# A change to a kernel

A Trainium2 kernel in Tile. Each change is traced through the code before it is run; then its result is given, and at the end why.

## The inputs

From the reference program:

~~~python
D_MODEL = 2048
BATCH = 1
SEQ = 256
DEPTH = 2
N_MIXERS = 2
N_HGRN_LAYERS = (DEPTH + N_MIXERS - 1) // N_MIXERS
N_NSA_LAYERS = DEPTH // N_MIXERS
RMS_EPS = 1e-6
HGRN_HEAD_DIM = 128
HGRN_HEADS = D_MODEL // HGRN_HEAD_DIM
HGRN_WIDTH = HGRN_HEADS * HGRN_HEAD_DIM
HGRN_CHUNK = 64
NSA_HEAD_DIM = 128
NSA_HEADS = D_MODEL // NSA_HEAD_DIM
NSA_KV_GROUPS = 4
NSA_HPG = NSA_HEADS // NSA_KV_GROUPS
NSA_WIDTH = NSA_HEADS * NSA_HEAD_DIM
NSA_KV_WIDTH = NSA_KV_GROUPS * NSA_HEAD_DIM
N_BRANCH = 3
CMP_BLOCK = 32
CMP_STRIDE = 16
SEL_BLOCK = 64
N_SELECT = 16
WINDOW = 512
PHI_HIDDEN = 128
Q_BLOCK = 32
NSA_PROJ_SIZES = (NSA_WIDTH,) + (NSA_KV_WIDTH,) * 6 + (NSA_HEADS * N_BRANCH, NSA_WIDTH)
NSA_PROJ = sum(NSA_PROJ_SIZES)
NUM_BUCKETS = 32
MAX_DISTANCE = 128
NEG_INF = -1e30
FORCE_SCORE = 1e9
kernel_name = "hybrid_hgrn2_nsa_interleaved"
_first_inputs = setup_inputs
_narrow_inputs = setup_inputs
~~~

The reference program's inputs, by name, type and shape:

~~~text
x: float32 [1, 256, 2048]
norm_gains: float32 [2, 2048]
final_gain: float32 [2048]
rel_bias: float32 [32, 16]
hgrn_lb: float32 [3, 2048]
hgrn_w_in: float32 [1, 2048, 8192]
hgrn_head_gain: float32 [1, 128]
hgrn_w_out: float32 [1, 2048, 2048]
nsa_w_in: float32 [1, 2048, 7216]
nsa_pe_k: float32 [1, 32, 128]
nsa_pe_v: float32 [1, 32, 128]
nsa_phi_k_w1: float32 [1, 4096, 128]
nsa_phi_k_b1: float32 [1, 128]
nsa_phi_k_w2: float32 [1, 128, 128]
nsa_phi_v_w1: float32 [1, 4096, 128]
nsa_phi_v_b1: float32 [1, 128]
nsa_phi_v_w2: float32 [1, 128, 128]
nsa_w_out: float32 [1, 2048, 2048]
~~~

## The kernel

This version passes the check below. Parts that the changes do not touch are left out, as marked.

~~~python
from contextlib import ExitStack
import concourse.bass as bass
import concourse.tile as tile
from concourse import mybir
from concourse._compat import with_exitstack
from concourse.masks import make_identity
F32 = mybir.dt.float32
F32R = mybir.dt.float32r
I32 = mybir.dt.int32
U32 = mybir.dt.uint32
AF = mybir.ActivationFunctionType
ALU = mybir.AluOpType
AX = mybir.AxisListType
P = 128
D = 2048
S = 256
KT = D // P
NH = 16
HD = 128
G = 4
EPS = 1e-6
NEG = -1e30
PIECE = 1024
RAW_BUFS = 6
SPLIT_BUFS = 4
LOAD_AHEAD = 8
SPLIT_AHEAD = 4
BIAS_BUFS = 2
SILU_SLOT = (2, 1, 2, 0)
CMP_BLOCK = 32
CMP_STRIDE = 16
NCMP = (S - CMP_BLOCK) // CMP_STRIDE + 1
QSCALE = HD ** -0.5
BUCKETS = 32
T5_LO = [0, 1, 2, 3, 4, 5, 6, 7, 8, 9, 10, 11, 12, 13, 14, 15]
T5_LO += [min(n for n in range(16, 129) if n ** 16 >= 16 ** 16 * 8 ** k) for k in range(16)]
C_Q, C_KC, C_VC, C_KS, C_VS, C_KW, C_VW, C_GATE, C_Z = 0, 2048, 2560, 3072, 3584, 4096, 4608, 5120, 5168
@with_exitstack
def kernel_body(ctx: ExitStack, tc: tile.TileContext, x, norm_gains, final_gain, rel_bias,
# ... lines 40 to 44 left out
    w_in1, w_out1, w_in2, w_out2 = hgrn_w_in[0], hgrn_w_out[0], nsa_w_in[0], nsa_w_out[0]
    const = ctx.enter_context(tc.tile_pool(name="const", bufs=1))
    dram = ctx.enter_context(tc.tile_pool(name="dram", bufs=1, space=bass.MemoryType.DRAM))
    raws = ctx.enter_context(tc.tile_pool(name="raws", bufs=RAW_BUFS))
    splits = ctx.enter_context(tc.tile_pool(name="splits", bufs=SPLIT_BUFS))
    psm = ctx.enter_context(tc.tile_pool(name="psm", bufs=4, space=bass.MemoryType.PSUM))
    psa = ctx.enter_context(tc.tile_pool(name="psa", bufs=4, space=bass.MemoryType.PSUM))
    ypool = ctx.enter_context(tc.tile_pool(name="ypool", bufs=1))
    ctx.enter_context(tc.manual_schedule())
    def main_bank():
        return psm.tile([P, 512], F32, tag="main", name="mainps")
    def aux_bank():
        return psa.tile([P, 512], F32, tag="aux", name="auxps")
    gn = const.tile([32, P], F32, name="gn")
    nc.scalar.dma_start(gn, norm_gains.rearrange("a (h d) -> (a h) d", d=P))
    ident = const.tile([P, P], F32, name="ident")
    make_identity(nc, ident)
    nc.scalar.activation(ident[:, 0:1], ident[:, 0:1], AF.Identity)
    mhalf = const.tile([P, 8], F32, name="mhalf")
    nc.gpsimd.memset(mhalf, -0.5)
    def rstd_of(dst, ssq, n):
        nc.gpsimd.tensor_scalar(dst, ssq, 1.0 / n, EPS, op0=ALU.mult, op1=ALU.add)
        nc.gpsimd.tensor_tensor(dst, dst, mhalf[:, :dst.shape[-1]], op=ALU.pow)
    def bcast_rows(dst, scaled, rstd):
        yield
        tp = aux_bank()
        for tt in range(2):
            nc.tensor.transpose(tp[:, tt * P:(tt + 1) * P], rstd[:, tt:tt + 1].to_broadcast([P, P]), ident)
        yield
        nc.vector.tensor_copy(dst, tp[:, :S])
        nc.vector.tensor_scalar(scaled, tp[:, :S], QSCALE, None, op0=ALU.mult)
    plan = []
    loaded, parts = {}, {}
    steps = []
    state = {"load": 0, "hi": 0, "lo": 0}
    def per_piece(ncols):
        return max(1, PIECE // ncols)
    def add_own(load, fn, done=None):
        plan.append((dict(load=load, fn=fn, done=done, before=None), None, bool(done)))
    def add_chunk(w, c0, ncols, kind, src, done=None, before=None, late=False, extra=None, cuts=None):
        n = max(1, PIECE // ncols)
        if cuts is None:
            cuts = [list(range(k, min(k + n, KT))) for k in range(0, KT, n)]
        ch = dict(w=w, c0=c0, n=ncols, kind=kind, src=src, done=done, before=before, late=late)
        for i, kts in enumerate(cuts):
            plan.append((ch, kts, i == len(cuts) - 1))
            for more in (extra or {}).get(i, ()):
                more()
    def emit_load(i):
        ch, kts, _ = plan[i]
        raw = raws.tile([P, PIECE], F32, tag="raw", name="raw")
        if ch is None or "load" in ch:
            (kts if ch is None else ch["load"])(raw)
            return raw
        n = ch["n"]
        nc.sync.dma_start(raw[:, :len(kts) * n].rearrange("p (k c) -> p k c", c=n),
                          ch["w"][kts[0] * P:(kts[-1] + 1) * P, ch["c0"]:ch["c0"] + n]
                          .rearrange("(k p) c -> p k c", p=P))
        return raw
    def emit_hi(i):
        ch, kts, _ = plan[i]
        raw = loaded.pop(i)
        if ch is None:
            return None
        m = PIECE if kts is None else len(kts) * ch["n"]
        hi = splits.tile([P, PIECE], F32R, tag="hi", name="hi")
        nc.scalar.copy(hi[:, :m], raw[:, :m])
        return raw, hi
    def emit_lo(i):
        ch, kts, _ = plan[i]
        if ch is None:
            return
        m = PIECE if kts is None else len(kts) * ch["n"]
        raw, hi = parts[i]
        lo = splits.tile([P, PIECE], F32R, tag="lo", name="lo")
        nc.vector.tensor_sub(lo[:, :m], raw[:, :m], hi[:, :m].bitcast(F32))
        if kts is None:
            parts[i] = hi, lo
            return
        parts[i] = [t[:, :m].rearrange("p (k c) -> p k c", c=ch["n"]) for t in (hi, lo)]
    def mm3(dst, ah, al, bh, bl, first, last):
        for n, (a, b) in enumerate(((ah, bh), (ah, bl), (al, bh))):
            nc.tensor.matmul(dst, a, b, start=first and n == 0, stop=last and n == 2, skip_group_check=True)
    def emit_products(i, between=None):
        ch, kts, last = plan[i]
        if kts is None:
            ch["fn"](*parts.pop(i))
            return
        n = ch["n"]
        ah, al = ch["src"]
        if kts[0] == 0:
            if ch["kind"] == "t":
                ch["ps"] = [main_bank() for _ in range(n // P)]
            elif 2 * n <= 512 and not ch["late"]:
                ps = main_bank()
                ch["ps"] = [ps[:, :n], ps[:, n:2 * n]]
            else:
                ch["ps"] = [main_bank()[:, :n] for _ in range(2)]
            ch["one"] = ch["kind"] == "n" and 2 * n <= 512 and not ch["late"]
            ch["held"] = []
        def feature_major(f, k, hv, lv):
            fs, ps = slice(f * P, (f + 1) * P), ch["ps"][f]
            nc.tensor.matmul(ps, hv[:, fs], xx[:, k].rearrange("p a t -> p (a t)"), start=k == 0, stop=False,
                             skip_group_check=True)
            nc.tensor.matmul(ps[:, S:], lv[:, fs], xh[:, k], start=False, stop=k == KT - 1, skip_group_check=True)
        def token_major(k, hv, lv, tts):
            for tt in tts:
                ts = slice(tt * P, (tt + 1) * P)
                mm3(ch["ps"][tt], ah[:, k, ts], al[:, k, ts], hv, lv, k == 0 and (tt == 0 or not ch["one"]),
                    k == KT - 1)
        hv, lv = parts.pop(i)
        if ch["late"] and kts[0] * n >= PIECE:
            ch["held"] += [(k, hv[:, j], lv[:, j]) for j, k in enumerate(kts)]
            if last:
                for tt in range(2):
                    for k, h, l in ch["held"]:
                        token_major(k, h, l, (tt,))
                    ch["late"](tt, ch["ps"][tt])
            return
        if ch["kind"] == "t":
            for f in range(n // P):
                for j, k in enumerate(kts):
                    feature_major(f, k, hv[:, j], lv[:, j])
                if f == 1 and between:
                    between()
            return
        for j, k in enumerate(kts):
            token_major(k, hv[:, j], lv[:, j], (0, 1))
    def run(gen, delay=0):
        def late():
            for _ in range(2 * delay):
                yield
            yield from gen
        steps.append(late())
    def advance():
        for g in list(steps):
            try:
                next(g)
            except StopIteration:
                steps.remove(g)
    def drain():
        while steps:
            advance()
    def beyond(i, ahead):
        while ahead > 0 and i < len(plan):
            ahead -= plan[i][0] is not None
            i += 1
        return i
    def prefetch(i, ahead):
        n = len(plan)
        while state["hi"] < beyond(i, ahead):
            parts[state["hi"]] = emit_hi(state["hi"])
            state["hi"] += 1
        while state["lo"] < beyond(i, ahead - 1):
            emit_lo(state["lo"])
            state["lo"] += 1
        while state["load"] < min(n, i + LOAD_AHEAD, state["lo"] + RAW_BUFS):
            loaded[state["load"]] = emit_load(state["load"])
            state["load"] += 1
    def start_piece(i):
        while state["hi"] <= min(i, len(plan) - 1):
            j = state["hi"]
            ch, kts, _ = plan[j]
            if ch and ch["before"]:
                ch["before"](kts)
            prefetch(j, 1)
            while state["lo"] <= j:
                emit_lo(state["lo"])
                state["lo"] += 1
            prefetch(j, 0)
    def flush():
        start_piece(2)
        finished = None
        for i, (ch, kts, last) in enumerate(plan):
            starting = ch is not None and ch["before"]
            if ch is not None:
# ... lines 221 to 223 left out
                advance()
            if not starting:
                prefetch(i, SPLIT_AHEAD)
            if ch is None:
                continue
            emit_products(i, (lambda: start_piece(i + 3)) if starting else None)
            if last and ch["done"]:
                finished = lambda ch=ch: ch["done"](ch.get("ps"))
            advance()
    x1_dram = dram.tile([S, D], F32, name="x1_dram")
    brev_dram = dram.tile([P, NH, 384], F32, name="brev_dram")
    ctxs = {n: ExitStack() for n in ("xg", "start")}
    xgp = ctxs["xg"].enter_context(tc.tile_pool(name="xgp", bufs=1))
    xx = xgp.tile([P, KT, 2, S], F32R, name="xx")
    xh, xl = xx[:, :, 0], xx[:, :, 1]
    yh = ypool.tile([P, KT, S], F32R, name="yh")
    yl = ypool.tile([P, KT, S], F32R, name="yl")
    rstd0 = const.tile([P, 2], F32, name="rstd0")
    rstd1 = const.tile([P, 2], F32, name="rstd1")
    rbc = const.tile([P, S], F32, name="rbc")
    rbcq = const.tile([P, S], F32, name="rbcq")
    pcol = const.tile([P, 2, P], F32, name="pcol")
    gcol = const.tile([P, 32], F32, name="gcol")
    lb = const.tile([P, NH], F32, name="lb")
    oml = const.tile([P, NH], F32, name="oml")
    masks = const.tile([P, 6, 32], U32, name="masks")
    rowmask = const.tile([P, 1], F32, name="rowmask")
# ... lines 251 to 253 left out
    hgain = pcol[:, 0, 48:49]
    def gather(ps, outs):
        outs = [o[:, a * S:(a + 1) * S] for o in outs for a in range(2)]
        for p, o in zip(ps, outs):
            nc.scalar.copy(o, p[:, S:])
        for p, o in zip(ps, outs):
            nc.vector.tensor_add(o, p[:, :S], o)
    flat = lambda ap: ap.rearrange("p a t -> p (a t)")
    sp = ctxs["start"].enter_context(tc.tile_pool(name="start", bufs=1))
    xt = sp.tile([P, 2, D], F32, name="xt")
    ssqp = sp.tile([P, 2, 4], F32, name="ssqp")
    ssq = sp.tile([P, 2], F32, name="ssq")
    junk = sp.tile([P, 512], F32, name="junk")
    def load_x(c):
        cs = slice(c * 256, (c + 1) * 256)
        nc.sync.dma_start(xt[:, :, cs], x_rows[:, cs].rearrange("(t p) c -> p t c", p=P))
    def split_x(kts):
        if kts[0] % 2:
            return
# ... lines 273 to 285 left out
    def norm_x():
        for _ in range(3):
            yield
        for c in range(4):
            for tt in range(2):
                nc.scalar.activation(junk, xt[:, tt, c * 512:(c + 1) * 512], AF.Square,
                                     accum_out=ssqp[:, tt, c:c + 1])
                yield
                yield
        nc.vector.reduce_sum(ssq, ssqp, axis=AX.X)
        rstd_of(rstd0, ssq, D)
    prow = sp.tile([P, 2, P], F32, name="prow")
    brev = const.tile([NH, 384], F32, name="brev")
    rb = sp.tile([BUCKETS, NH], F32, name="rb")
    def setup():
        si = sp.tile([P, 32], I32, name="si")
        ti = sp.tile([P, 32], I32, name="ti")
        nc.gpsimd.iota(si, pattern=[[0, 32]], base=0, channel_multiplier=1)
        nc.gpsimd.iota(ti, pattern=[[1, 32]], base=0, channel_multiplier=0)
        pidx = sp.tile([P, 1], F32, name="pidx")
        nc.gpsimd.iota(pidx, pattern=[[0, 1]], base=0, channel_multiplier=1, allow_small_or_imprecise_dtypes=True)
        thr = sp.tile([P, 7, 32], F32, name="thr")
        for l in range(7):
            nc.gpsimd.memset(thr[:, l], float(2 ** l // 2))
        bk = sp.tile([BUCKETS, 256], F32, name="bk")
        for b in range(BUCKETS):
            n0, n1 = T5_LO[b], (T5_LO[b + 1] if b + 1 < BUCKETS else 256)
            nc.gpsimd.memset(bk[:, 256 - n1:256 - n0], float(b))
        nc.gpsimd.memset(brev[:, 256:], NEG)
        for _ in range(6):
            yield
        nc.vector.tensor_scalar(si, si, 31, None, op0=ALU.bitwise_and)
        xi = sp.tile([P, 32], I32, name="xi")
        nc.vector.tensor_tensor(xi, si, ti, op=ALU.bitwise_xor)
        nc.vector.tensor_scalar(rowmask, pidx, float(CMP_BLOCK - 1), None, op0=ALU.is_ge)
        oneh = sp.tile([BUCKETS, 256], F32, name="oneh")
        nc.vector.tensor_scalar(oneh, bk, pidx[:BUCKETS], None, op0=ALU.is_equal)
        gt = sp.tile([P, 32], F32, name="gt")
        nc.vector.tensor_tensor(gt, ti, si, op=ALU.is_ge)
        xf = sp.tile([P, 32], F32, name="xf")
# ... lines 326 to 328 left out
        cg = sp.tile([P, 7, 32], F32, name="cg")
        nc.vector.tensor_tensor(cg, xf[:, None, :].to_broadcast([P, 7, 32]), thr, op=ALU.is_ge)
        nc.vector.tensor_mul(cg, cg, gt[:, None, :].to_broadcast([P, 7, 32]))
        mf = sp.tile([P, 6, 32], F32, name="mf")
# ... lines 333 to 336 left out
        yield
        pp = aux_bank()
        for i in range(2):
            nc.tensor.transpose(pp[:, i * P:(i + 1) * P], prow[:, i, :], ident)
        nc.tensor.matmul(pp[:NH, 256:512], rb, oneh, start=True, stop=True)
        yield
        nc.vector.tensor_copy(pcol.rearrange("p a b -> p (a b)"), pp[:, :2 * P])
        nc.vector.tensor_copy(brev[:, :256], pp[:NH, 256:512])
        yield
        lb3 = pcol[:, 0, 0:48].rearrange("p (a h) -> p a h", a=3)
        lbm = sp.tile([P, NH], F32, name="lbm")
        lbe = sp.tile([P, 3, NH], F32, name="lbe")
        nc.vector.tensor_max(lbm, lb3[:, 0], lb3[:, 1])
        nc.vector.tensor_max(lbm, lbm, lb3[:, 2])
        nc.vector.tensor_sub(lbe, lb3, lbm[:, None, :].to_broadcast([P, 3, NH]))
        yield
        nc.scalar.activation(lbe, lbe, AF.Exp)
        lbs = sp.tile([P, NH], F32, name="lbs")
# ... lines 355 to 358 left out
        nc.vector.tensor_mul(lb, lbe[:, 0], lbs)
        nc.vector.tensor_scalar(oml, lb, -1.0, 1.0, op0=ALU.mult, op1=ALU.add)
    def store_bias():
        for i in range(4):
            hs = slice(4 * i, 4 * i + 4)
            nc.gpsimd.dma_start(brev_dram[:, hs].rearrange("p h j -> h p j"),
                                brev[hs, None, :].to_broadcast([4, P, 384]))
            for _ in range(4):
                yield
    HG = {}
    def f_done(ps):
        for a in range(2):
            HG["F", a] = HG["pool"].tile([P, 512], F32, tag=f"Fg{a}", name="Fg")
            HG["K", a] = HG["pool"].tile([P, 512], F32, tag=f"Kg{a}", name="Kg")
        gather(ps, [HG["K", a] for a in range(2)])
    def f_of(s):
        for a in range(2):
            nc.vector.tensor_mul(pair(HG["K", a]), pair(HG["K", a]), rb2)
        yield
        yield
        for a in range(2):
            nc.scalar.activation(HG["F", a], HG["K", a], AF.Sigmoid)
            nc.scalar.activation(HG["K", a], HG["K", a], AF.Sigmoid, scale=-1.0)
            yield
            yield
        for a in range(2):
            Fg, Kg = HG["F", a], HG["K", a]
            for h in range(2):
                hs = slice(h * S, (h + 1) * S)
                c = 4 * s + 2 * a + h
                nc.vector.tensor_scalar(Fg[:, hs], Fg[:, hs], oml[:, c:c + 1], lb[:, c:c + 1],
                                        op0=ALU.mult, op1=ALU.add)
                nc.vector.tensor_scalar(Kg[:, hs], Kg[:, hs], oml[:, c:c + 1], None, op0=ALU.mult)
            yield
            yield
    def q_done(ps):
        for a in range(2):
            HG["Q", a] = HG["pool"].tile([P, 2, 512], F32, tag=f"QQ{a}", name="QQ")
        gather(ps, [HG["Q", a][:, 0] for a in range(2)])
        for a in range(2):
            nc.vector.tensor_mul(pair(HG["Q", a][:, 0]), pair(HG["Q", a][:, 0]), rbq2)
    def v_done(ps):
        vt = HG["pool"].tile([P, 2, 512], F32, tag="vt", name="vt")
        for tt in range(2):
            nc.scalar.activation(vt[:, tt], ps[tt], AF.Copy, scale=rstd0[:, tt:tt + 1])
        HG["v"] = vt
    def z_done(ps):
        sz = HG["pool"].tile([P, 2, 512], F32, tag="sz", name="sz")
        for tt in range(2):
            nc.scalar.activation(sz[:, tt], ps[tt], AF.Silu, scale=rstd0[:, tt:tt + 1])
        HG["z"] = sz
    def scores_of(a):
# ... lines 411 to 413 left out
        TT = HG["pool"].tile([P, 512], F32, tag=f"TT{a}", name="TT")
# ... lines 415 to 417 left out
        for l, h in enumerate((1, 2, 4, 8, 16, 32, 64, 128)):
# ... lines 419 to 445 left out
            if h < 128:
# ... lines 447 to 452 left out
                if h < 64:
# ... lines 454 to 456 left out
                    T = Tn
# ... lines 458 to 475 left out
    def mix_of(s, a):
        hg = HG["pool"]
        ST, vt, sz = HG["ST", a], HG["v"], HG["z"]
        yield
        o = aux_bank()
        ov = o.rearrange("p (t h d) -> p t h d", t=2, h=2)
        for hh in range(2):
            vs = [vt[:, tt, (2 * a + hh) * P:(2 * a + hh + 1) * P] for tt in range(2)]
            nc.tensor.matmul(ov[:, 0, hh], ST[:, hh, 0], vs[0], start=True, stop=True)
            nc.tensor.matmul(ov[:, 1, hh], ST[:, hh, 1], vs[0], start=True, stop=False)
            nc.tensor.matmul(ov[:, 1, hh], ST[:, hh, 2], vs[1], start=False, stop=True)
        yield
        oss = hg.tile([P, 4], F32, tag="oss", name="oss")
        rs = hg.tile([P, 4], F32, tag="rs", name="rs")
        y = hg.tile([P, 2, 2, P], F32, tag=f"y{a}", name="y")
        for tt in range(2):
            for hh in range(2):
                nc.scalar.activation(y[:, tt, hh], ov[:, tt, hh], AF.Square,
                                     accum_out=oss[:, 2 * tt + hh:2 * tt + hh + 1])
        rstd_of(rs, oss, HD)
        yield
        yield
        for tt in range(2):
            for hh in range(2):
                nc.vector.scalar_tensor_tensor(y[:, tt, hh], ov[:, tt, hh], rs[:, 2 * tt + hh:2 * tt + hh + 1],
                                               sz[:, tt, (2 * a + hh) * P:(2 * a + hh + 1) * P],
                                               op0=ALU.mult, op1=ALU.mult)
        yield
        yield
        yield
        yt = aux_bank()
        for hh in range(2):
            for tt in range(2):
                nc.tensor.transpose(yt[:, hh * S + tt * P:hh * S + (tt + 1) * P], y[:, tt, hh], ident)
        yield
        us = slice(4 * s + 2 * a, 4 * s + 2 * a + 2)
        dh, dl = (t[:, us].rearrange("p h t -> p (h t)") for t in (yh, yl))
        nc.scalar.activation(dh, yt, AF.Identity, scale=hgain)
        yield
        nc.vector.scalar_tensor_tensor(dl, yt, hgain, dh.bitcast(F32), op0=ALU.mult, op1=ALU.subtract)
    def open_hg():
        drain()
        ctxs.pop("start").close()
        ctxs["hg"] = ExitStack()
        HG["pool"] = ctxs["hg"].enter_context(tc.tile_pool(name="hg", bufs=1))
        for a in range(2):
            HG["ST", a] = HG["pool"].tile([P, 2, 3, P], F32, name=f"ST{a}")
            nc.gpsimd.memset(HG["ST", a], 0.0)
            HG["S32", a] = HG["pool"].tile([P, 4, 32], F32, name=f"S32{a}")
            nc.gpsimd.memset(HG["S32", a], 0.0)
    X = (xh, xl)
    for s in range(4):
        def on_f(ps, s=s):
            if s == 0:
                open_hg()
            if s == 0:
                run(bcast_rows(rbc, rbcq, rstd0))
                run(store_bias(), 8)
            f_done(ps)
            run(f_of(s), 1 if s == 0 else 0)
        def on_q(ps):
            q_done(ps)
            run(scores_of(0))
            run(scores_of(1))
        def on_z(ps, s=s):
            z_done(ps)
            run(mix_of(s, 0))
            run(mix_of(s, 1), 1)
        add_chunk(w_in1, 2048 + 512 * s, 512, "t", X, on_f, before=split_x if s == 0 else None,
                  cuts=[[0], [1]] + [[k, k + 1] for k in range(2, KT, 2)] if s == 0 else None)
        add_chunk(w_in1, 512 * s, 512, "t", X, on_q)
        add_chunk(w_in1, 4096 + 512 * s, 512, "n", X, v_done)
        add_chunk(w_in1, 6144 + 512 * s, 512, "n", X, on_z)
    ssq1 = const.tile([P, 2, 4], F32, name="ssq1")
    ssum = const.tile([P, 2], F32, name="ssum")
    tok = lambda ap, c0, n: ap[:, c0:c0 + n].rearrange("(t p) c -> p t c", p=P)
    res = {}
    def residual(name, ap, c0, n):
        return lambda: plan.append((None, residual_load(name, ap, c0, n), False))
    def residual_load(name, ap, c0, n):
        def load(raw):
            res[name] = raw[:, :2 * n].rearrange("p (t c) -> p t c", t=2)
            nc.sync.dma_start(res[name], tok(ap, c0, n))
        return load
    def x1_of(c, ps):
        x1p, xr = ctxs["x1p"], res["x", c]
        x1 = x1p.tile([P, 2, 512], F32, tag="x1", name="x1")
        sq = x1p.tile([P, 512], F32, tag="sq", name="sq")
        for tt in range(2):
# ... lines 565 to 576 left out
        ks = [4 * c + i for i in range(4)]
        srcs = [tps[i // 2][:, (i % 2) * S:(i % 2 + 1) * S] for i in range(4)]
        for k, src in zip(ks, srcs):
            nc.scalar.activation(xh[:, k, :], src, AF.Identity, scale=gcol[:, 16 + k:17 + k])
        yield
        for k, src in zip(ks, srcs):
# ... lines 583 to 585 left out
        for tt in range(2):
# ... lines 587 to 595 left out
    def on_x1(c):
        def done(ps):
            if c == 0:
                drain()
                ctxs.pop("hg").close()
                ctxs["x1c"] = ExitStack()
                ctxs["x1p"] = ctxs["x1c"].enter_context(tc.tile_pool(name="x1p", bufs=2))
            run(x1_of(c, ps))
        return done
# ... lines 605 to 607 left out
    NS = {}
    def open_ns():
        drain()
        ctxs.pop("x1p")
        ctxs.pop("x1c").close()
        ctxs["ns"] = ExitStack()
        NS["p2"] = ctxs["ns"].enter_context(tc.tile_pool(name="ns", bufs=2))
        n1 = ctxs["ns"].enter_context(tc.tile_pool(name="ns1", bufs=1))
        for name, shape in (("K", [P, G, 536]), ("Vs", [P, 2, 512]), ("Vw", [P, 2, 512])):
            NS[name] = [n1.tile(shape, F32R, name=name + part) for part in "hl"]
        NS["gate"] = n1.tile([P, 2, NH, 3], F32, name="gate")
        NS["one"] = n1.tile([P, 1], F32, name="one")
        nc.gpsimd.memset(NS["one"], 1.0)
        scratch = NS["p2"].tile([P, 816], F32, tag="L", name="scratch", bufs=1)
        NS["w2k"], NS["w2v"] = scratch[:, 0:P], scratch[:, P:2 * P]
        NS["abs"] = scratch[:66, 256:512]
        NS["hid"], NS["gelu"] = (scratch[:, c0:c0 + 64].rearrange("p (g n) -> p g n", g=G) for c0 in (512, 576))
        NS["bia"] = scratch[:, 640:641]
        nc.gpsimd.memset(NS["hid"][:, :, NCMP:], 0.0)
        for name, shape in (("Vc", [P, 512]), ("pc", [P, 2, 2, P])):
            NS[name] = n1.tile(shape, F32R, name=name)
            nc.gpsimd.memset(NS[name].bitcast(F32), 0.0)
        nc.gpsimd.dma_start(NS["w2k"], phi_k_w2[0])
        nc.gpsimd.dma_start(NS["w2v"], phi_v_w2[0])
    def kc_done(name, *args):
        def done(ps):
            if name == "kc":
                open_ns()
            kz = [NS["p2"].tile([P, 2, S], F32, tag="zs", name="kz") for _ in range(2)]
            gather(ps, [flat(k) for k in kz])
            for j in range(2):
                nc.vector.tensor_mul(kz[j], kz[j], rb2)
            run(compress(name, kz, *args))
        return done
    def compress(name, kz, pe0):
        ns = NS["p2"]
        kh = ns.tile([P, 66 * 16], F32R, tag="ot", name="kh")
        kl = ns.tile([P, 66 * 16], F32R, tag="ot", name="kl")
        pe = pcol[:, 1, pe0:pe0 + 32]
        srcs = [(slice(512 * j, 512 * j + 512), kz[j].rearrange("p a t -> p (a t)")) for j in range(2)]
        srcs.append((slice(1024, 1056), pe))
        yield
        for cs, src in srcs:
            nc.scalar.copy(kh[:, cs], src)
        yield
        yield
        for cs, src in srcs:
            nc.vector.tensor_sub(kl[:, cs], src, kh[:, cs].bitcast(F32))
        NS[name] = [t.rearrange("p (m q) -> p m q", q=16) for t in (kh, kl)]
    def compress_products(name, i):
        def products(wh, wl):
            if i == 0:
                NS[name, "ps"] = aux_bank()
            kh, kl = NS[name]
            wh, wl = (t.rearrange("p (a q c) -> p a q c", a=2, q=4) for t in (wh, wl))
            for q in range(4):
                mm3(NS[name, "ps"][:66, :256], kh[:, :, 4 * i + q], kl[:, :, 4 * i + q], wh[:, :, q, :], wl[:, :, q, :],
                    i == 0 and q == 0, i == 3 and q == 3)
        return products
# ... lines 667 to 691 left out
        yield
        cp = aux_bank()
        finish(cp, hid_all)
    def split_of(src, hi, lo, col=None):
        for s_, h in zip(src, hi):
            if col is None:
                nc.scalar.copy(h, s_)
            else:
                nc.scalar.activation(h, s_, AF.Copy, scale=col[0])
                col = col[1:] + col[:1]
        yield
        yield
        for s_, h, l in zip(src, hi, lo):
            if col is None:
                nc.vector.tensor_sub(l, s_, h.bitcast(F32))
            else:
                nc.vector.scalar_tensor_tensor(l, s_, col[0], h.bitcast(F32), op0=ALU.mult, op1=ALU.subtract)
                col = col[1:] + col[:1]
    def finish_k(cp, hid):
        n = NCMP + 1
        nc.tensor.matmul(cp[:, :G * n], NS["w2k"], hid.rearrange("p g n -> p (g n)"), start=True, stop=True)
        cp = cp[:, :G * n].rearrange("p (g n) -> p g n", g=G)
        run(split_of([cp, cp[:, :, 0:8]], *([t[:, :, 264:280], t[:, :, 0:8]] for t in NS["K"])))
    def finish_v(cp, hid):
        for g in range(G):
            nc.tensor.matmul(cp[:NCMP, g * P:(g + 1) * P], hid[:, g, :NCMP], NS["w2v"], start=True, stop=True)
        v, cp = NS["Vc"], cp[:NCMP]
        nc.scalar.copy(v[0:NCMP], cp)
        nc.scalar.copy(v[32:32 + NCMP], cp)
        nc.vector.tensor_sub(v[64:64 + NCMP], cp, v[0:NCMP].bitcast(F32))
    def k_done(off):
        def done(ps):
            ks = [NS["p2"].tile([P, 2, S], F32, tag="zs", name="ks") for _ in range(2)]
            gather(ps, [flat(k) for k in ks])
            for j in range(2):
                nc.vector.tensor_mul(ks[j], ks[j], rb2)
            run(split_of(ks, *([t[:, 2 * j:2 * j + 2, off:off + 256] for j in range(2)] for t in NS["K"])))
        return done
    def vs_done(ps):
        run(split_of(ps, *([t[:, tt] for tt in range(2)] for t in NS["Vs"]),
                     [rstd1[:, tt:tt + 1] for tt in range(2)]))
    def vw_done(j):
        n = 280 if j == 0 else 232
        def done(ps):
            gate = NS["gate"]
            run(split_of([p[:, :n] for p in ps], *([t[:, tt, 280 * j:280 * j + n] for tt in range(2)] for t in NS["Vw"]),
                         [rstd1[:, tt:tt + 1] for tt in range(2)]))
            if j == 1:
                for tt in range(2):
                    nc.scalar.activation(gate[:, tt].rearrange("p h c -> p (h c)"), ps[tt][:, 232:280], AF.Sigmoid,
                                         scale=rstd1[:, tt:tt + 1])
                NS["bias"] = {}
                for a in range(2):
                    get_bias(0, a)
                nc.vector.tensor_scalar(gate[:, 0, :, 0], gate[:, 0, :, 0], rowmask, None, op0=ALU.mult)
        return done
    def q_done1(g):
        def done(ps):
            qs = [NS["p2"].tile([P, 2, S], F32, tag="zs", name="qs") for _ in range(2)]
            gather(ps, [flat(q) for q in qs])
            for a in range(2):
                nc.vector.tensor_mul(qs[a], qs[a], rbq2)
                run(q_split(g, a, qs[a]), 1 + 2 * a)
            if g == 0:
                for n in range(G):
                    run(attend(n), 12 * n + 2)
        return done
    def q_split(g, a, q):
        NS["q", g, a] = [NS["p2"].tile([P, 2, S], F32R, tag="q" + part, name="q" + part, bufs=3) for part in "hl"]
        yield from split_of([q], *([t] for t in NS["q", g, a]))
    def get_bias(g, a):
        b = NS["p2"].tile([P, 2, S], F32, tag="bias", name="bias", bufs=BIAS_BUFS)
        src = brev_dram[:, 4 * g + 2 * a:4 * g + 2 * a + 2, :]
        nc.gpsimd.dma_start(b, bass.AP(tensor=src.tensor, offset=src.offset + HD - 1,
                                       ap=[[NH * 384 - 1, P], [384, 2], [1, S]]))
        NS["bias"][a] = b
    def attend(g):
        ns, gate = NS["p2"], NS["gate"]
        gs = slice(g * P, (g + 1) * P)
        bias = NS["bias"]
        pT, L = {}, {}
        def logits(h):
# ... lines 774 to 780 left out
            l = ns.tile([P, 816], F32, tag="L", name="L", bufs=1)
            mx = ns.tile([P, 6], F32, tag="mx", name="mx")
            sm = ns.tile([P, 6], F32, tag="sm", name="sm")
            bi = bias[h // 2][:, h % 2]
            nc.gpsimd.memset(l[:, 263:288], 0.0)
            prt = ((1, b0[:, 8:136], bi[:, 128:256], l[:, 0:128]),
                   (0, b0[:, 0:7], bi[:, 159:256:16], l[:, 256:263]),
                   (2, b0[:, 136:264], bi[:, 128:256], l[:, 128:256]),
                   (4, b1[:, 0:256], bi, l[:, 304:560]),
                   (3, b1[:, 256:271], bi[:, 31:256:16], l[:, 288:303]),
                   (5, b2[:, 0:256], bi, l[:, 560:816]))
            L[h] = l, sm, prt, mx
        def biased(h):
            l, sm, prt, mx = L[h]
            for i, lg, b, dst in prt:
                nc.vector.tensor_tensor_reduce(out=dst, in0=lg, in1=b, op0=ALU.add, op1=ALU.max, scale=1.0,
                                               scalar=-3e38, accum_out=mx[:, i:i + 1])
            nc.vector.tensor_scalar(mx, mx, -1.0, None, op0=ALU.mult)
        def exps(h):
            l, sm, prt, mx = L[h]
            for i, lg, b, dst in prt:
                nc.scalar.activation(dst, dst, AF.Exp, bias=mx[:, i:i + 1], accum_out=sm[:, i:i + 1])
        def weigh(h):
            l, sm, prt, _ = L[h]
            sm3 = sm.rearrange("p (t c) -> p t c", t=2)
            nc.vector.reciprocal(sm, sm)
            nc.vector.tensor_mul(sm3, sm3, gate[:, :, 4 * g + h, :])
            for i, lg, b, dst in prt:
                if i in (4, 5):
                    nc.scalar.activation(dst, dst, AF.Copy, scale=sm[:, i:i + 1])
                else:
                    nc.vector.tensor_scalar(dst, dst, sm[:, i:i + 1], None, op0=ALU.mult)
        def transposes(h):
            l, _, _, _ = L.pop(h)
            a, hh = h // 2, h % 2
            if hh == 0:
                pT[a] = [ns.tile([P, 6, 2, P], F32R, tag="p" + part, name="p" + part, bufs=1) for part in "hl"]
            t1, t2 = aux_bank(), aux_bank()
            for i, c0 in enumerate((0, 128, 304, 432)):
                nc.tensor.transpose(t1[:, i * P:(i + 1) * P], l[:, c0:c0 + P], ident)
            for i, c0 in enumerate((560, 688)):
                nc.tensor.transpose(t2[:, i * P:(i + 1) * P], l[:, c0:c0 + P], ident)
            nc.tensor.transpose(t2[:47, 256:384], l[:, 256:303], ident)
            L["t", h] = t1, t2
# ... lines 825 to 841 left out
        def values(a, half):
            if half == 0:
                pT["o"] = aux_bank()
                if a == 0:
                    ot = ns.tile([P, 66 * 16], F32, tag="ot", name="ot")
# ... lines 847 to 856 left out
        def values_out(a):
            o = pT["o"]
            nc.scalar.copy(pT["ot"][:, 2 * a:2 * a + 2], o.rearrange("p (t h c) -> p h t c", t=2, h=2))
        turns = {}
        def at(slot, after, f, *a):
            turns.setdefault(2 * slot + after, []).append((f, a))
# ... lines 863 to 876 left out
        for n in range(max(turns) + 1):
            for f, a in turns.get(n, ()):
                f(*a)
            yield
    def z_done1(g):
        def done(ps):
            zs = [NS["p2"].tile([P, 2, S], F32, tag="zs", name="zs") for _ in range(2)]
            gather(ps, [flat(z) for z in zs])
            run(gated(g, zs, NS.pop(("o", g))))
        return done
    def gated(g, zs, ov):
        ks = [slice(4 * g + 2 * a, 4 * g + 2 * a + 2) for a in range(2)]
        for a in range(2):
            nc.vector.tensor_mul(zs[a], zs[a], rb2)
        for _ in range(2 * SILU_SLOT[g] + 1):
            yield
        for a in range(2):
            nc.scalar.activation(zs[a], zs[a], AF.Silu)
        if g + 1 < G:
            nc.scalar.activation(NS["one"], NS["one"], AF.Exp, scale=0.0)
        steps_between = (3, 2, 5) if g + 1 < G else (1, 2, 2)
        for _ in range(steps_between[0]):
            yield
        for a in range(2):
            nc.vector.tensor_mul(zs[a], zs[a], ov[:, a])
        for _ in range(steps_between[1]):
            yield
        for a in range(2):
            nc.scalar.copy(yh[:, ks[a]], zs[a])
        for _ in range(steps_between[2]):
            yield
        for a in range(2):
            nc.vector.tensor_sub(yl[:, ks[a]], zs[a], yh[:, ks[a]].bitcast(F32))
    def w1_piece(name, w1, i, b1, finish):
        wv = w1[0].rearrange("(a q d) c -> d a q c", a=2, d=P)
        def load(raw):
            rv = raw.rearrange("p (a q c) -> p a q c", a=2, q=4)
            for a in range(2):
                nc.sync.dma_start(rv[:, a], wv[:, a, 4 * i:4 * i + 4])
        def done(_):
            run(phi(name, b1, finish))
        return lambda: add_own(load, compress_products(name, i), done if i == 3 else None)
    kw1 = lambda i: w1_piece("kc", phi_k_w1, i, pcol[:, 0, 49:50], finish_k)
    vw1 = lambda i: w1_piece("vc", phi_v_w1, i, pcol[:, 0, 50:51], finish_v)
    add_chunk(w_in2, C_KC, 512, "t", X, kc_done("kc", 0),
              extra={1: [residual(("x", 3), x_rows, 1536, 512)]})
    add_chunk(w_in2, C_VC, 512, "t", X, kc_done("vc", 32),
              extra={3 + i: [kw1(i)] for i in range(4)})
    add_chunk(w_in2, C_KS, 512, "t", X, k_done(8), extra={3 + i: [vw1(i)] for i in range(4)})
    add_chunk(w_in2, C_KW, 512, "t", X, k_done(280))
    add_chunk(w_in2, C_VS, 512, "n", X, vs_done)
    for j in range(2):
        add_chunk(w_in2, C_VW + 280 * j, 280, "n", X, vw_done(j))
    for kind, g in (("q", 0), ("q", 1), ("q", 2), ("z", 0), ("q", 3), ("z", 1), ("z", 2), ("z", 3)):
        if kind == "q":
            add_chunk(w_in2, C_Q + 512 * g, 512, "t", X, q_done1(g))
        else:
            add_chunk(w_in2, C_Z + 512 * g, 512, "t", X, z_done1(g))
    FN = {}
    def open_fin():
        drain()
        ctxs.pop("ns").close()
        ctxs.pop("xg").close()
        ctxs["fin"] = ExitStack()
        fin = ctxs["fin"].enter_context(tc.tile_pool(name="fin", bufs=1))
        for name, shape in (("x2", [P, 2, D]), ("fg", [P, D]), ("ssq", [P, 2, 4]), ("ss", [P, 2]), ("ms", [P, 2, 3]),
                            ("sq", [P, 512])):
            FN[name] = fin.tile(shape, F32, name="fin_" + name)
        nc.gpsimd.dma_start(FN["fg"], bass.AP(tensor=final_gain.tensor, offset=final_gain.offset,
                                              ap=[[0, P], [1, D]]))
    def x2_of(c, c0, n, ps):
        x2 = FN["x2"][:, :, c0:c0 + n]
        for tt in range(2):
            nc.vector.tensor_add(x2[:, tt], ps[tt], res["x1", c][:, tt])
        yield
        for tt in range(2):
            nc.scalar.activation(FN["sq"][:, :n], x2[:, tt], AF.Square, accum_out=FN["ssq"][:, tt, c:c + 1])
        yield
        for tt in range(2):
            nc.vector.tensor_mul(x2[:, tt], x2[:, tt], FN["fg"][:, c0:c0 + n])
        if c == 3:
            mean_so_far()
    def x2_done(c, c0, n):
        def done(ps):
            if c == 0:
                open_fin()
            run(x2_of(c, c0, n, ps))
        return done
    def finish(tt, ps):
        ms, x2, fg = FN["ms"][:, tt], FN["x2"][:, tt], FN["fg"]
        nc.vector.tensor_add(x2[:, 1792:], ps, res["x1", 4][:, tt])
        nc.vector.tensor_tensor_reduce(out=FN["sq"][:, :256], in0=x2[:, 1792:], in1=x2[:, 1792:], op0=ALU.mult,
                                       op1=ALU.add, scale=1.0 / D, scalar=ms[:, 0:1], accum_out=ms[:, 1:2])
        nc.gpsimd.tensor_tensor(ms[:, 2:3], ms[:, 1:2], mhalf[:, :1], op=ALU.pow)
        rows, rs = out_rows[tt * P:(tt + 1) * P], ms[:, 2:3]
        nc.scalar.activation(x2[:, 0:512], x2[:, 0:512], AF.Copy, scale=rs)
        nc.vector.tensor_scalar(x2[:, 512:1024], x2[:, 512:1024], rs, None, op0=ALU.mult)
        nc.scalar.dma_start(rows[:, 0:512], x2[:, 0:512])
        nc.sync.dma_start(rows[:, 512:1024], x2[:, 512:1024])
        nc.vector.tensor_scalar(x2[:, 1024:1792], x2[:, 1024:1792], rs, None, op0=ALU.mult)
        nc.vector.scalar_tensor_tensor(x2[:, 1792:], x2[:, 1792:], rs, fg[:, 1792:], op0=ALU.mult, op1=ALU.mult)
        nc.sync.dma_start(rows[:, 1024:], x2[:, 1024:])
    def mean_so_far():
        for tt in range(2):
            nc.vector.reduce_sum(FN["ss"][:, tt:tt + 1], FN["ssq"][:, tt], axis=AX.X)
            nc.vector.tensor_scalar(FN["ms"][:, tt, 0:1], FN["ss"][:, tt:tt + 1], 1.0 / D, EPS, op0=ALU.mult, op1=ALU.add)
    cols = [(0, 512), (512, 512), (1024, 512), (1536, 256), (1792, 256)]
    for c, (c0, n) in enumerate(cols):
        last = c == len(cols) - 1
# ... lines 986 to 1013 left out
_INS = ['x', 'norm_gains', 'final_gain', 'rel_bias', 'hgrn_lb', 'hgrn_w_in', 'hgrn_head_gain', 'hgrn_w_out',
        'nsa_w_in', 'nsa_pe_k', 'nsa_pe_v', 'nsa_phi_k_w1', 'nsa_phi_k_b1', 'nsa_phi_k_w2',
        'nsa_phi_v_w1', 'nsa_phi_v_b1', 'nsa_phi_v_w2', 'nsa_w_out']
_OUTS = [((1, 256, 2048), 'float32')]
def kernel(**inputs):
# ... lines 1019 to 1025 left out
    for name in _INS:
        a = _np.ascontiguousarray(inputs[name])
        arrays[f"in_{name}_dram"] = a
        args.append(nc.dram_tensor(f"in_{name}_dram", a.shape, _mybir.dt.from_np(a.dtype), kind="ExternalInput").ap())
    for i, (shape, dtype) in enumerate(_OUTS):
        dt = _mybir.dt.from_np(_np.dtype(dtype))
        args.append(nc.dram_tensor(f"out_{i}_dram", shape, dt, kind="ExternalOutput").ap())
# ... lines 1033 to 1038 left out
~~~

## The check

Each version is built for the chip and then run in the instruction-level simulator with its race detector on. The run must end, and the outputs must be finite and agree with the reference within bounds. A version can fail by a data race, a semaphore race, a deadlock, NaN or inf, wrong values, a read of memory that it has not written, or a refusal by the build. The simulator fills memory that was never written with NaN and refuses most reads of bytes that still belong to an earlier tile. Tile gives a tile its slot at its first write; tiles of one tag take their slots in the order in which the code first writes them, while other ready work may be reordered; a deadlock over slots is found when the kernel is built.

## Change 1, to the kernel above

~~~diff
--- before.py
+++ after.py
@@ -81,11 +81,11 @@
         return max(1, PIECE // ncols)
     def add_own(load, fn, done=None):
         plan.append((dict(load=load, fn=fn, done=done, before=None), None, bool(done)))
-    def add_chunk(w, c0, ncols, kind, src, done=None, before=None, late=False, extra=None, cuts=None):
+    def add_chunk(w, c0, ncols, kind, src, done=None, before=None, late=False, extra=None, cuts=None, take=None):
         n = max(1, PIECE // ncols)
         if cuts is None:
             cuts = [list(range(k, min(k + n, KT))) for k in range(0, KT, n)]
-        ch = dict(w=w, c0=c0, n=ncols, kind=kind, src=src, done=done, before=before, late=late)
+        ch = dict(w=w, c0=c0, n=ncols, kind=kind, src=src, done=done, before=before, late=late, take=take)
         for i, kts in enumerate(cuts):
             plan.append((ch, kts, i == len(cuts) - 1))
             for more in (extra or {}).get(i, ()):
@@ -227,11 +227,13 @@
             if ch is None:
                 continue
             emit_products(i, (lambda: start_piece(i + 3)) if starting else None)
+            if last and ch.get("take"):
+                ch["take"](ch["ps"])
             if last and ch["done"]:
                 finished = lambda ch=ch: ch["done"](ch.get("ps"))
             advance()
     x1_dram = dram.tile([S, D], F32, name="x1_dram")
-    brev_dram = dram.tile([P, NH, 384], F32, name="brev_dram")
+    bias_dram = dram.tile([NH, 384], F32, name="bias_dram")
     ctxs = {n: ExitStack() for n in ("xg", "start")}
     xgp = ctxs["xg"].enter_context(tc.tile_pool(name="xgp", bufs=1))
     xx = xgp.tile([P, KT, 2, S], F32R, name="xx")
@@ -295,7 +297,7 @@
         nc.vector.reduce_sum(ssq, ssqp, axis=AX.X)
         rstd_of(rstd0, ssq, D)
     prow = sp.tile([P, 2, P], F32, name="prow")
-    brev = const.tile([NH, 384], F32, name="brev")
+    brow = const.tile([NH, 384], F32, name="brow")
     rb = sp.tile([BUCKETS, NH], F32, name="rb")
     def setup():
         si = sp.tile([P, 32], I32, name="si")
@@ -310,8 +312,8 @@
         bk = sp.tile([BUCKETS, 256], F32, name="bk")
         for b in range(BUCKETS):
             n0, n1 = T5_LO[b], (T5_LO[b + 1] if b + 1 < BUCKETS else 256)
-            nc.gpsimd.memset(bk[:, 256 - n1:256 - n0], float(b))
-        nc.gpsimd.memset(brev[:, 256:], NEG)
+            nc.gpsimd.memset(bk[:, n0:n1], float(b))
+        nc.gpsimd.memset(brow, NEG)
         for _ in range(6):
             yield
         nc.vector.tensor_scalar(si, si, 31, None, op0=ALU.bitwise_and)
@@ -341,7 +343,7 @@
         nc.tensor.matmul(pp[:NH, 256:512], rb, oneh, start=True, stop=True)
         yield
         nc.vector.tensor_copy(pcol.rearrange("p a b -> p (a b)"), pp[:, :2 * P])
-        nc.vector.tensor_copy(brev[:, :256], pp[:NH, 256:512])
+        nc.vector.tensor_copy(brow[:, HD - 1:HD - 1 + 256], pp[:NH, 256:512])
         yield
         lb3 = pcol[:, 0, 0:48].rearrange("p (a h) -> p a h", a=3)
         lbm = sp.tile([P, NH], F32, name="lbm")
@@ -359,14 +361,12 @@
         nc.vector.tensor_mul(lb, lbe[:, 0], lbs)
         nc.vector.tensor_scalar(oml, lb, -1.0, 1.0, op0=ALU.mult, op1=ALU.add)
     def store_bias():
-        for i in range(4):
-            hs = slice(4 * i, 4 * i + 4)
-            nc.gpsimd.dma_start(brev_dram[:, hs].rearrange("p h j -> h p j"),
-                                brev[hs, None, :].to_broadcast([4, P, 384]))
-            for _ in range(4):
-                yield
+        nc.gpsimd.dma_start(bias_dram, brow)
+        yield
     HG = {}
-    def f_done(ps):
+    def f_take(ps):
+        if "pool" not in HG:
+            open_hg()
         for a in range(2):
             HG["F", a] = HG["pool"].tile([P, 512], F32, tag=f"Fg{a}", name="Fg")
             HG["K", a] = HG["pool"].tile([P, 512], F32, tag=f"Kg{a}", name="Kg")
@@ -391,10 +391,11 @@
                 nc.vector.tensor_scalar(Kg[:, hs], Kg[:, hs], oml[:, c:c + 1], None, op0=ALU.mult)
             yield
             yield
-    def q_done(ps):
+    def q_take(ps):
         for a in range(2):
             HG["Q", a] = HG["pool"].tile([P, 2, 512], F32, tag=f"QQ{a}", name="QQ")
         gather(ps, [HG["Q", a][:, 0] for a in range(2)])
+    def q_done():
         for a in range(2):
             nc.vector.tensor_mul(pair(HG["Q", a][:, 0]), pair(HG["Q", a][:, 0]), rbq2)
     def v_done(ps):
@@ -527,23 +528,20 @@
     for s in range(4):
         def on_f(ps, s=s):
             if s == 0:
-                open_hg()
-            if s == 0:
                 run(bcast_rows(rbc, rbcq, rstd0))
                 run(store_bias(), 8)
-            f_done(ps)
             run(f_of(s), 1 if s == 0 else 0)
         def on_q(ps):
-            q_done(ps)
+            q_done()
             run(scores_of(0))
             run(scores_of(1))
         def on_z(ps, s=s):
             z_done(ps)
             run(mix_of(s, 0))
             run(mix_of(s, 1), 1)
-        add_chunk(w_in1, 2048 + 512 * s, 512, "t", X, on_f, before=split_x if s == 0 else None,
+        add_chunk(w_in1, 2048 + 512 * s, 512, "t", X, on_f, take=f_take, before=split_x if s == 0 else None,
                   cuts=[[0], [1]] + [[k, k + 1] for k in range(2, KT, 2)] if s == 0 else None)
-        add_chunk(w_in1, 512 * s, 512, "t", X, on_q)
+        add_chunk(w_in1, 512 * s, 512, "t", X, on_q, take=q_take)
         add_chunk(w_in1, 4096 + 512 * s, 512, "n", X, v_done)
         add_chunk(w_in1, 6144 + 512 * s, 512, "n", X, on_z)
     ssq1 = const.tile([P, 2, 4], F32, name="ssq1")
@@ -629,12 +627,14 @@
             nc.gpsimd.memset(NS[name].bitcast(F32), 0.0)
         nc.gpsimd.dma_start(NS["w2k"], phi_k_w2[0])
         nc.gpsimd.dma_start(NS["w2v"], phi_v_w2[0])
+    def zs_take(ps):
+        if "p2" not in NS:
+            open_ns()
+        NS["zs"] = [NS["p2"].tile([P, 2, S], F32, tag="zs", name="zs") for _ in range(2)]
+        gather(ps, [flat(z) for z in NS["zs"]])
     def kc_done(name, *args):
         def done(ps):
-            if name == "kc":
-                open_ns()
-            kz = [NS["p2"].tile([P, 2, S], F32, tag="zs", name="kz") for _ in range(2)]
-            gather(ps, [flat(k) for k in kz])
+            kz = NS["zs"]
             for j in range(2):
                 nc.vector.tensor_mul(kz[j], kz[j], rb2)
             run(compress(name, kz, *args))
@@ -692,15 +692,15 @@
         yield
         cp = aux_bank()
         finish(cp, hid_all)
-    def split_of(src, hi, lo, col=None):
+    def split_of(src, hi, lo, col=None, apart=2):
         for s_, h in zip(src, hi):
             if col is None:
                 nc.scalar.copy(h, s_)
             else:
                 nc.scalar.activation(h, s_, AF.Copy, scale=col[0])
                 col = col[1:] + col[:1]
-        yield
-        yield
+        for _ in range(apart):
+            yield
         for s_, h, l in zip(src, hi, lo):
             if col is None:
                 nc.vector.tensor_sub(l, s_, h.bitcast(F32))
@@ -721,8 +721,7 @@
         nc.vector.tensor_sub(v[64:64 + NCMP], cp, v[0:NCMP].bitcast(F32))
     def k_done(off):
         def done(ps):
-            ks = [NS["p2"].tile([P, 2, S], F32, tag="zs", name="ks") for _ in range(2)]
-            gather(ps, [flat(k) for k in ks])
+            ks = NS["zs"]
             for j in range(2):
                 nc.vector.tensor_mul(ks[j], ks[j], rb2)
             run(split_of(ks, *([t[:, 2 * j:2 * j + 2, off:off + 256] for j in range(2)] for t in NS["K"])))
@@ -735,7 +734,7 @@
         def done(ps):
             gate = NS["gate"]
             run(split_of([p[:, :n] for p in ps], *([t[:, tt, 280 * j:280 * j + n] for tt in range(2)] for t in NS["Vw"]),
-                         [rstd1[:, tt:tt + 1] for tt in range(2)]))
+                         [rstd1[:, tt:tt + 1] for tt in range(2)], apart=0))
             if j == 1:
                 for tt in range(2):
                     nc.scalar.activation(gate[:, tt].rearrange("p h c -> p (h c)"), ps[tt][:, 232:280], AF.Sigmoid,
@@ -747,8 +746,7 @@
         return done
     def q_done1(g):
         def done(ps):
-            qs = [NS["p2"].tile([P, 2, S], F32, tag="zs", name="qs") for _ in range(2)]
-            gather(ps, [flat(q) for q in qs])
+            qs = NS["zs"]
             for a in range(2):
                 nc.vector.tensor_mul(qs[a], qs[a], rbq2)
                 run(q_split(g, a, qs[a]), 1 + 2 * a)
@@ -761,9 +759,8 @@
         yield from split_of([q], *([t] for t in NS["q", g, a]))
     def get_bias(g, a):
         b = NS["p2"].tile([P, 2, S], F32, tag="bias", name="bias", bufs=BIAS_BUFS)
-        src = brev_dram[:, 4 * g + 2 * a:4 * g + 2 * a + 2, :]
-        nc.gpsimd.dma_start(b, bass.AP(tensor=src.tensor, offset=src.offset + HD - 1,
-                                       ap=[[NH * 384 - 1, P], [384, 2], [1, S]]))
+        src = bias_dram[4 * g + 2 * a:4 * g + 2 * a + 2, :]
+        nc.gpsimd.dma_start(b, bass.AP(tensor=src.tensor, offset=src.offset, ap=[[1, P], [384, 2], [1, S]]))
         NS["bias"][a] = b
     def attend(g):
         ns, gate = NS["p2"], NS["gate"]
@@ -782,6 +779,7 @@
             mx = ns.tile([P, 6], F32, tag="mx", name="mx")
             sm = ns.tile([P, 6], F32, tag="sm", name="sm")
             bi = bias[h // 2][:, h % 2]
+            bi = bass.AP(tensor=bi.tensor, offset=bi.offset + S - 1, ap=[list(bi.ap[0]), [-1, S]])
             nc.gpsimd.memset(l[:, 263:288], 0.0)
             prt = ((1, b0[:, 8:136], bi[:, 128:256], l[:, 0:128]),
                    (0, b0[:, 0:7], bi[:, 159:256:16], l[:, 256:263]),
@@ -880,9 +878,7 @@
             yield
     def z_done1(g):
         def done(ps):
-            zs = [NS["p2"].tile([P, 2, S], F32, tag="zs", name="zs") for _ in range(2)]
-            gather(ps, [flat(z) for z in zs])
-            run(gated(g, zs, NS.pop(("o", g))))
+            run(gated(g, NS["zs"], NS.pop(("o", g))))
         return done
     def gated(g, zs, ov):
         ks = [slice(4 * g + 2 * a, 4 * g + 2 * a + 2) for a in range(2)]
@@ -894,7 +890,7 @@
             nc.scalar.activation(zs[a], zs[a], AF.Silu)
         if g + 1 < G:
             nc.scalar.activation(NS["one"], NS["one"], AF.Exp, scale=0.0)
-        steps_between = (3, 2, 5) if g + 1 < G else (1, 2, 2)
+        steps_between = (3, 2, 4) if g + 1 < G else (1, 2, 2)
         for _ in range(steps_between[0]):
             yield
         for a in range(2):
@@ -918,20 +914,20 @@
         return lambda: add_own(load, compress_products(name, i), done if i == 3 else None)
     kw1 = lambda i: w1_piece("kc", phi_k_w1, i, pcol[:, 0, 49:50], finish_k)
     vw1 = lambda i: w1_piece("vc", phi_v_w1, i, pcol[:, 0, 50:51], finish_v)
-    add_chunk(w_in2, C_KC, 512, "t", X, kc_done("kc", 0),
+    add_chunk(w_in2, C_KC, 512, "t", X, kc_done("kc", 0), take=zs_take,
               extra={1: [residual(("x", 3), x_rows, 1536, 512)]})
-    add_chunk(w_in2, C_VC, 512, "t", X, kc_done("vc", 32),
+    add_chunk(w_in2, C_VC, 512, "t", X, kc_done("vc", 32), take=zs_take,
               extra={3 + i: [kw1(i)] for i in range(4)})
-    add_chunk(w_in2, C_KS, 512, "t", X, k_done(8), extra={3 + i: [vw1(i)] for i in range(4)})
-    add_chunk(w_in2, C_KW, 512, "t", X, k_done(280))
+    add_chunk(w_in2, C_KS, 512, "t", X, k_done(8), take=zs_take, extra={3 + i: [vw1(i)] for i in range(4)})
+    add_chunk(w_in2, C_KW, 512, "t", X, k_done(280), take=zs_take)
     add_chunk(w_in2, C_VS, 512, "n", X, vs_done)
     for j in range(2):
         add_chunk(w_in2, C_VW + 280 * j, 280, "n", X, vw_done(j))
     for kind, g in (("q", 0), ("q", 1), ("q", 2), ("z", 0), ("q", 3), ("z", 1), ("z", 2), ("z", 3)):
         if kind == "q":
-            add_chunk(w_in2, C_Q + 512 * g, 512, "t", X, q_done1(g))
+            add_chunk(w_in2, C_Q + 512 * g, 512, "t", X, q_done1(g), take=zs_take)
         else:
-            add_chunk(w_in2, C_Z + 512 * g, 512, "t", X, z_done1(g))
+            add_chunk(w_in2, C_Z + 512 * g, 512, "t", X, z_done1(g), take=zs_take)
     FN = {}
     def open_fin():
         drain()
~~~

### Trace

1. The hunks, in order.
 - `add_chunk` gains `take`, stored in `ch`. `flush` calls `ch["take"](ch["ps"])` right after the last products.
 - `brev_dram [P, NH, 384]` becomes `bias_dram [NH, 384]`, and const tile `brev` becomes `brow`.
 - `setup`: bucket memsets use `n0:n1`, `brow` is filled with NEG, and the PSUM copy goes to columns 127..382.
 - `store_bias`: one DMA.
 - `f_done` becomes `f_take`, which opens the hg pool. `q_done` splits into `q_take` and `q_done`. `on_f` and `on_q` follow.
 - `zs_take` opens the ns pool and gathers into `NS["zs"]`; the done functions read that.
 - `split_of` gains `apart`; `vw_done` uses 0.
 - `get_bias` reads with partition step 1. `logits` reverses `bi` by a hand-built AP.
 - `gated`: 5 yields become 4.

2. Bias values. In the old form, distance n sat at column 255-n and b[p,s] read column 127+s-p, so n = 128+p-s, with NEG from column 256 on. In the new form, distance n sits at column 127+n. The DMA gives b[p,u] = row[p+u]. The reversed `bi` gives bi[p,s] = b[p,255-s] = row[p+255-s], so n = 128+p-s again. At p=0, s=255: column 0, NEG; the old column was 382, also NEG. At p=127, s=0: column 382, n=255; the old column was 0, n=255. At p=0, s=128: column 127, n=0. All three agree.

3. Is every `brow` column written? `memset(brow, NEG)` covers 0..383, then `tensor_copy` covers 127..382 (256 columns) from `pp[:NH, 256:512]`. Columns 0..126 and 383 stay NEG. `bk[:, n0:n1]` spans 0..255 over all buckets: the last ends at 256. Both writers touch columns 127..382 of one tile, so Tile orders them.

4. DRAM bounds. The largest source offset is 14*384 + 127 + 384 + 255 = 6142, inside 16*384 = 6144. The source rows overlap between partitions, and a DMA source may repeat bytes. The Trainium skill's page on DMA limits only the destination. The write of `bias_dram` is emitted in `store_bias`, delayed 16 steps, well before `get_bias`. The read still goes through `src.tensor`, so the dependency has its tensor.

5. The reversed AP. `bias[h // 2][:, h % 2]` has offset 0 or 256; adding 255 gives 255 or 511. Walking -1 over 256 elements ends at 0 or 256, inside the 512-element row. `bi[:, 159:256:16]` has 7 elements, start offset 255-159 = 96, step -16, last 0. `bi[:, 31:256:16]` has 15, start 224, last 0. They match 7 and 15 in `lg` and `dst`. Dim 0 keeps the tile's partition step, as the Trainium skill's SBUF page requires, and step -1 is an element step along the partition. Could the tile tracker misjudge a negative step? The operand still names the bias tile, and nothing printed suggests the range is lost; this remains a small residual risk.

6. `take` against missing keys: own chunks built by `add_own` lack `take`, and `ch.get("take")` returns None. Every chunk with a take is kind "t", so `ch["ps"]` holds four banks set at `kts[0] == 0`, which is what `gather` expects. Gather is now emitted right after the last products, before the `advance()` that follows them, so bank release comes earlier and the ACT copies wait only for PE work already emitted.

7. Does opening hg in `f_take` close `start` too early? It runs after the last products of the first chunk, whose inputs `split_x` has already written; `open_hg` calls `drain()` first, so `setup` and `norm_x` are finished in emission. `on_f` then queues `bcast_rows` ahead of `f_of`. `bcast_rows` writes `rbc` on its third advance; `f_of` with delay 1 does its multiply on its third advance too, later in the list. The order holds. K is gathered before `f_of` reads it.

8. `open_ns` in `zs_take`: it runs after KC's last products, drains `x1_of`, and pops `x1p`. The `rb2` multiplies in `kc_done` come one piece later, after the drain. `"p2" not in NS` is true once only.

9. `zs` slots: tag `zs`, `bufs=2`, two tiles per take. Under `tc.manual_schedule()` each engine issues in the written order, so here a new take needs every reader of the previous pair already emitted. Each piece has two advances. The lines that call `finished` are left out; they sit ahead of the first advance in the `if ch is not None` block. With done there at piece 0 of the next chunk, the advances before that chunk's take are 7*2 + 1 = 15.

10. `gated` for g=0, slot 2: multiply at advance 1, then 5 yields, Silu at 6, then 3, product at 9, then 2, copy at 11, then 5 in the old form: subtract at 16. That would fall after a take at 15, leaving a read of a pair whose slots are being taken. The new 4 puts the subtract at advance 15, just before the take. g=2 is the same, g=1 ends at 13. g=3 has no later zs take. This closes exactly.

11. The other zs readers: `compress` copies at advance 2 and subtracts at 4. `split_of` for `k_done` ends at 3. `q_split` with a=1 has delay 3, so 6 yields, copy at 7, subtract at 9. All are below 15. Extra own pieces between VC and KS pieces only add advances. `NS["zs"]` is replaced at the next take, after the done that captured it.

12. HG slots: F, K and Q have `bufs=1`. `f_of` ends about advance 11 or less, before the scores start. From `on_q(s)` to `f_take(s+1)` there are 47 advances instead of 48; Q has 63. `scores_of` is partly left out, so its yield count is unseen; its eight levels would need about six yields each to fill 47. Nothing printed shows an overrun.

13. `split_of` with `apart=0`: the copies rotate `col` twice, returning it to its start, and the subtracts follow in the same advance, with hi from ACT to DVE tracked by Tile. VW's two banks are freed earlier than before, which helps q0's four-bank allocation. With n=280, `2*n` exceeds 512, so these are separate banks.

14. Space: `brow` has `brev`'s size, the zs tiles are unchanged in tag and size, and DRAM shrinks. No on-chip growth.

15. Weighing. The bias index algebra agrees, and the earlier gather is matched by the shorter `gated` wait. The riskiest new access is the take's write into the zs slots, closed by `steps_between = (3, 2, 4)`, which puts the last reader at advance 15. Left over are the unseen length of `scores_of` and the negative-step operand. The forecast is a pass.

Verdict before the run: it passes the check (chance of passing: 83 in 100).

### Result

The version passed the check. It also gave the right result on a Trainium2 chip.

## Why change 1 passed

A near version deadlocked:

~~~text
DeadlockException: Deadlock detected!
Tile zs_8189 (needed by I-8191, InstTensorCopy from kernel.py::260) is waiting for a slot of tag 'zs' (without tag= or offset=, a tile's tag is its name) of pool 'ns' (bufs=2); all of that tag's slots are held by zs_7815, zs_7816.
Tile mainps_8227 (needed by I-8231, InstMatmult from kernel.py::147) is waiting for a slot of tag 'main' of pool 'psm' (bufs=4); all of that tag's slots are held by mainps_7860, mainps_7861, mainps_7862, mainps_7863.
[cut]
~~~

From that version to this one:

~~~diff
--- before.py
+++ after.py
@@ -891,5 +891,5 @@
         if g + 1 < G:
             nc.scalar.activation(NS["one"], NS["one"], AF.Exp, scale=0.0)
-        steps_between = (3, 2, 5) if g + 1 < G else (1, 2, 2)
+        steps_between = (3, 2, 4) if g + 1 < G else (1, 2, 2)
         for _ in range(steps_between[0]):
             yield
~~~

The place most likely to break is the first write of a new `zs` pair in `zs_take`. Tag `zs` has two slots and each take fills both, and under `tc.manual_schedule()` each engine issues in the written order, so here every read of the old pair must already be emitted. With `done` run before the first advance of a piece (those lines are left out), the take comes after 7*2 + 1 = 15 advances.

For g = 0 and 2, `gated` runs the first multiply at advance 1, Silu at 6, the product at 9, the copy at 11 and the final `tensor_sub` at 11 + 4 = 15. `steps_between = (3, 2, 4)` keeps that last read ahead of the take.

With 5 the subtract falls at 16, behind the take. The message fits: `zs_8189`, needed by an `InstTensorCopy`, waits while `zs_7815` and `zs_7816` hold both slots. Likely the gather's scalar copies wait for the old pair's subtracts, which sit on the vector queue behind the gather's adds, which need those copies. The PE then waits for `main` banks that the gather has not read out.

That a tile takes its slot at its first write comes from the check's statement; that the slot stays held until the old tile's last read is borne out by the message and the one-line repair.

The trace in hindsight. The forecast was right, by the right cause. Steps 9 and 10 decided it: take at 15, subtract at 15 with 4 yields and 16 with 5, all of which recount.

Step 6 is false where it says "the ACT copies wait only for PE work already emitted": they also wait for `zs` slots, as the near version's message shows. Step 9 takes that up.

Step 9 rested on the left-out lines that call `finished`; the near version's deadlock agrees with its count. Step 12 left the length of `scores_of` open, and step 5 the negative-step bias operand; the pass settles both for the check, and the chip's right result supports the operand.

To carry over. When a change moves a tile's first write earlier relative to a generator that reads the slot's previous tile, count the advances to the last read on every trip, since one yield too many can close a slot cycle.
